# A change to a kernel

A Trainium2 kernel in raw Bass. Each change is traced through the code before it is run; then its result is given, and at the end why.

## The inputs

From the reference program:

~~~python
D_MODEL = 1024
BATCH = 1
SEQ = 512
DEPTH = 1
CHUNK = 64
HEAD_DIM = 64
N_HEADS_FOX = 8
N_HEADS_CHUNK = 8
WIDTH_FOX = N_HEADS_FOX * HEAD_DIM
WIDTH_CHUNK = N_HEADS_CHUNK * HEAD_DIM
LEFT_CHUNKS = 8
BAND_CHUNKS = LEFT_CHUNKS + 1
REL_CLIP = 128
Q_BLOCK = 128
D_FF = 2816
CONV_WIDTH = 3
LN_EPS = 1e-5
N_MOD = 6
PROJ_SIZES = (WIDTH_FOX, WIDTH_FOX, WIDTH_FOX, N_HEADS_FOX,
              WIDTH_CHUNK, WIDTH_CHUNK, WIDTH_CHUNK, D_MODEL, D_MODEL)
PROJ_COLS = sum(PROJ_SIZES)
N_META = 16
EPS = 1e-6
ATT_HEADS = 8
ATT_KV_HEADS = 2
ATT_HEAD_DIM = 64
WINDOW = 128
WINDOW_CHUNKS = WINDOW // CHUNK
GLA_HEADS = 4
GLA_DK = 64
GLA_DV = 128
GLA_GATE_RANK = 16
GLA_GATE_TEMP = 16.0
ATT_Q = ATT_HEADS * ATT_HEAD_DIM
ATT_KV = ATT_KV_HEADS * ATT_HEAD_DIM
GLA_QK = GLA_HEADS * GLA_DK
GLA_V = GLA_HEADS * GLA_DV
SPLITS = (ATT_Q, ATT_KV, ATT_KV, GLA_QK, GLA_QK, GLA_V, GLA_V, GLA_GATE_RANK, D_MODEL, D_MODEL)
_drawn_inputs = setup_inputs
def setup_inputs(seed=0):
    out = dict(first_inputs(seed))
    for name, value in second_inputs(seed + 1).items():
        if name != "x":
            out[name + "_2"] = value
    return out
def setup_inputs(seed=0):
    import zlib
    import numpy as np
    out = dict(_drawn_inputs(seed))
    spreads = {}
    factors = {'rel_bias': 4.532,
     'conv_b': 8.0,
     'b_ada': 5.327,
     'ln1_b': 4.207,
     'ln2_b': 4.463,
     'ffn1_norm_2': 5.965,
     'mix_norm_2': 4.459,
     'gla_gate_b_2': 4.647,
     'gla_out_norm_2': 23.419,
     'att_sinks_2': 64.0,
     'ffn2_norm_2': 21.76}
    for name, (base, spread) in spreads.items():
        noise = np.random.default_rng([zlib.crc32(name.encode()), seed]).standard_normal(out[name].shape)
        drawn = base * np.exp(spread * noise) if base else spread * noise
        out[name] = __import__('jax').numpy.asarray(drawn.astype(out[name].dtype))
    for name, factor in factors.items():
        out[name] = (out[name] * factor).astype(out[name].dtype)
    return out
~~~

## The kernel

This version passes the check below. Parts that the changes do not touch are left out, as marked.

~~~python
from contextlib import ExitStack
import concourse.bass as bass
from concourse import mybir
FP32 = mybir.dt.float32
F32R = mybir.dt.float32r
BF16 = mybir.dt.bfloat16
ACT = mybir.ActivationFunctionType
ALU = mybir.AluOpType
AX = mybir.AxisListType
P = 128
D = 1024
KT = D // P
SEQ = 512
META = 16
TOK = SEQ + META
HALF = TOK // 2
NB = SEQ // P
HEAD = 64
HEADS = 8
CHUNK = 64
D_FF = 2816
FT = D_FF // P
FH = FT // 2
# ... lines 24 to 29 stand in the diff
ADA_LOW = 4
ADA_WOVEN = ADA_FIRST + 2
ADA_BAND = ADA_FIRST + 8
ADA_PAIR = 6
# ... lines 34 to 37 left out
WC = KT * 2 * P
WF = KT // 2 * P
WG = KT * P
WD = FH * P
QSCALE = HEAD ** -0.5
VECS = [("b_ada", ADA), ("conv_w", 3 * 2 * FT), ("conv_b", 2 * FT), ("ln1_g", KT), ("ln1_b", KT),
        ("ln2_g", KT), ("ln2_b", KT), ("ffn1_norm", KT), ("mix_norm", KT), ("ffn2_norm", KT),
        ("final_norm", KT), ("gla_gate_b", 2), ("gla_out_norm", 1), ("sinks", HEADS), ("b_f", 1)]
VEC_AT = {name: sum(w for _, w in VECS[:i]) for i, (name, _) in enumerate(VECS)}
VEC_COLS = sum(w for _, w in VECS)
# ... lines 48 to 52 left out
FRONT = [("Q", 0, 2), ("K", 0, 4), ("V", 0, 0), ("Q", 1, 3), ("K", 1, 5), ("V", 1, 1),
# ... lines 54 to 65 left out
BACK = [("low", 0, 0), ("Q", 0, 72), ("Q", 1, 73), ("KV", 0, 74), ("gq", 0, 75), ("gk", 0, 76), ("gv", 0, 77),
# ... lines 67 to 69 left out
BACK_LEAD = 4
# ... lines 71 to 95 left out
        self.c, self.at, self.words, self.held, self.n = chunk, array_index, words, held, n_batches
def plan():
    stages, c, held, seen = {}, 0, [0, 0], {}
    for name, words, nb in STAGES:
# ... lines 100 to 106 left out
class At:
    def __init__(self, base, step=0, i=0):
        self.base, self.step, self.i = base, step, i
    def __add__(self, k):
        return At(self.base + k, self.step, self.i)
    @property
    def n(self):
        return self.step * self.i + self.base if self.step else self.base
    @property
    def half(self):
        return (self.step // 2) * self.i + self.base // 2 if self.step else self.base // 2
    @property
    def odd(self):
        return self.base % 2
def build_program(nc, wts, wfg, wlow, wdown, wada, cond, vecs, xT, metaT, gate_w, band_rel, cf, cb, cw, cs, out):
    st, words = plan()
    n_chunks = len(words)
    with ExitStack() as ctx:
# ... lines 125 to 127 left out
        def sem(name):
            if name not in sems:
                sems[name] = ctx.enter_context(nc.semaphore(name))
            return sems[name]
        W_raw = sb("W_raw", [P, 2, WC], FP32)
        W_hi = sb("W_hi", [P, 2, WC], F32R)
        with ExitStack() as over:
            W_first = sb("W_first", [P, 2, WC], FP32, over)
        W_lo = sb("W_lo", [P, 2, WC], F32R)
# ... lines 137 to 141 left out
        H_hi = sb("H_hi", [P, KT, TOK], F32R)
        with ExitStack() as over:
            SQ = sb("SQ", [P, KT, TOK], FP32, over)
        H_lo = sb("H_lo", [P, KT, TOK], F32R)
        T = sb("T", [P, 3 * 2 * TOK], FP32)
        V = sb("V", [P, VEC_COLS], FP32)
# ... lines 148 to 153 left out
        one = sb("one", [P, 1], FP32)
        RSC = sb("RSC", [P, NB + 1], FP32)
        stats = sb("stats", [P, 3 * UNITS], FP32)
        stat = stats[:, :].rearrange("p (s t) -> p s t", s=6)
# ... lines 158 to 164 stand in the diff
            G_lo = sb("G_lo", [P, FT, TOK], F32R, over)
        with ExitStack() as over:
            N1 = sb("N1", [P, KT, TOK], FP32, over)
# ... lines 168 to 173 left out
        with ExitStack() as over:
# ... lines 175 to 182 left out
            with ExitStack() as first:
                F = sb("F", [HEADS, 3, SEQ], FP32, first)
# ... lines 185 to 209 left out
        with ExitStack() as over:
# ... lines 211 to 222 left out
            RS = sb("RS", [P, TOK], FP32, over)
# ... lines 224 to 240 left out
        PS = ctx.enter_context(nc.psum_tensor("PS", [P, 8, 512], FP32))
        w_loaded = [sem("w_loaded0"), sem("w_loaded1")]
        w_hi, w_lo = sem("w_hi"), sem("w_lo")
        w_used = sem("w_used")
# ... lines 245 to 252 left out
        def halves(tile, tok):
            return tile.rearrange("p (a t) -> p a t", a=1 if tok == SEQ else 2)
# ... lines 255 to 286 left out
        def back_bank(b, m):
            return 2 * (b % 2) + m
        def back_halves(b):
            return PS[:, back_bank(b, 0):back_bank(b, 0) + 2, 0:HALF]
        def score_bank(t):
            return PS[:, 4 + t % 2, :]
        TURNED, PVOUT = 6, 7
# ... lines 294 to 306 left out
        class Norm:
# ... lines 308 to 310 left out
            def sem(self, what):
                return sem(f"{self.family}_{what}")
# ... lines 313 to 343 left out
            def outs(self, bank):
# ... lines 345 to 362 left out
        LN_IN, LN_1, LN_MID, LN_2, RMS_1, RMS_MIX, RMS_2, RMS_OUT = norms
# ... lines 364 to 379 left out
        def square_tile(k):
            slot = (k - 1) % 3 + 1 if k else 0
# ... lines 382 to 394 left out
        def retire(ins, s, b):
            return ins.then_inc(psum_free[b.odd], 1)
# ... lines 397 to 407 left out
        def walk(eng, split, s, n, per, body, after_first=None, ahead=False):
            end = s.c + n * per
            after = words[end] if end < n_chunks else 0
            def chunks_of_round(i, step, size_after, skip=False):
                for k in range(per):
                    nxt = At(s.c + k + 1, step, i)
                    size = s.words[0] if k < per - 1 else size_after
# ... lines 415 to 436 left out
        def _(sp):
# ... lines 438 to 469 left out
            def load_ada(g):
                t0, t1 = ADA_GROUPS[g]
# ... lines 472 to 496 left out
        def _(pool):
# ... lines 498 to 509 left out
            pool.wait_ge(sem("f_pv"), 2 * HEADS)
            small_load(X[:, :, META:TOK], xT, "x_again")
            small_load(X[:, :, 0:META], metaT, "x_again")
            def low_parts(n, source):
                for k in range(KT):
                    pool.wait_ge(*n.reach("rounded", k + 1))
                    hi = H_hi[:, k, n.at:n.at + n.tok].bitcast(FP32)
                    pool.wait_ge(sem("pair_whole"), k + 1)
                    nc.gpsimd.tensor_tensor(H_lo[:, k, n.at:n.at + n.tok], source(k), hi, ALU.subtract).then_inc(n.sem("done"), 1)
            low_parts(LN_MID, lambda k: N1[:, k, 0:SEQ])
            pool.wait_ge(w_used, st["back"].c)
# ... lines 521 to 526 left out
        def _(pe):
            def mm(*a, **kw):
                return nc.tensor.matmul(*a, **kw)
            def chunk_ready(c):
                pe.wait_ge(w_lo, (c + 1).n)
            def group_free(s, b):
                sm, v = free_at(s, b)
                if not (isinstance(v, int) and v == 0):
                    pe.wait_ge(sm, v)
            def tile_ready(ready, k):
                if ready is not None:
                    pe.wait_ge(*ready(k))
            def normed(n):
# ... lines 540 to 545 stand in the diff
                    a = off + n * stride
                    wh, wl = W_hi[:, slot, a:a + P], W_lo[:, slot, a:a + P]
                    for m, (w, x) in enumerate(((wh, act_hi), (wh, act_lo), (wl, act_hi))):
                        for o, (t0, tn) in outs:
                            last = mm(o, w, x[:, k, t0:t0 + tn], start=start and n == 0 and m == 0,
                                      stop=stop and n == len(ks) - 1 and m == 2)
                return last
            def token_tile(o, tok0, slot, off, stride, n_cols, ready=None):
                for k in range(KT):
                    tile_ready(ready, k)
# ... lines 556 to 564 left out
            def project(s, c, b, tok, at, act_hi=H_hi, act_lo=H_lo, tiles=2, ready=None, within_first=None,
# ... lines 566 to 568 left out
                if ready is not None:
# ... lines 570 to 577 left out
                    last.then_inc(w_used, 1)
# ... lines 579 to 589 left out
                last.then_inc(w_used, 1)
# ... lines 591 to 624 left out
            def front_values(phase):
                n, g, pair, _, i0 = unit(phase * NB)
# ... lines 627 to 708 left out
            def win_scores(t):
# ... lines 710 to 716 left out
                prev, own, _ = win_blocks(i)
# ... lines 718 to 726 left out
            def win_output(phase):
                c = phase % 2 * 2 * P
                outs = [PS[rows_of(half), PVOUT, c:c + 2 * P] for half in range(2)]
# ... lines 730 to 852 left out
            def down_last(s):
                def products(part, half, first, n):
                    ks = range(FH * half + first, FH * half + first + n)
# ... lines 856 to 880 left out
            def win_steps():
                for t in range(WIN_STEPS):
                    v = t - 3
                    if t == 1:
# ... lines 885 to 887 left out
                        for n in range(NB + 1):
                            t0 = META + n * P if n < NB else 0
# ... lines 890 to 903 left out
                            pe.wait_ge(sem("gate_raw"), 2)
# ... lines 905 to 919 left out
            def gla_keys():
# ... lines 921 to 923 left out
                for m in range(2):
                    for n in range(NB + 1):
                        t0 = META + n * P if n < NB else 0
# ... lines 927 to 939 left out
            def gla_scores(m):
# ... lines 941 to 944 left out
                for n in range(NB):
                    for hh in range(2):
                        r, t0 = rows_of(hh), META + n * P
# ... lines 948 to 950 left out
            def gla_out(m):
                bank = 6 - 2 * m
                pe.wait_ge(sem("am_ready"), 2 * m + 2)
                for n in range(NB):
# ... lines 955 to 957 left out
                    for c in (2 * n, 2 * n + 1):
                        for hh in range(2):
                            r, t0 = rows_of(hh), META + c * CHUNK
# ... lines 961 to 987 left out
            def back_tokens(s, k, b, blocks, off, n_cols, out_of):
# ... lines 989 to 991 left out
                for blk in blocks:
                    tok0 = META + blk * P if blk < NB else 0
                    for kt in range(KT):
                        a = kt * 2 * P + off
                        wh, wl = W_hi[:, c.odd, a:a + n_cols], W_lo[:, c.odd, a:a + n_cols]
                        xh, xl = H_hi[:, kt, tok0:tok0 + P], H_lo[:, kt, tok0:tok0 + P]
                        for m, (x, w) in enumerate(((xh, wh), (xh, wl), (xl, wh))):
                            if count % 2 == 0:
                                yield
# ... lines 1001 to 1010 stand in the diff
                        for half in range(2):
# ... lines 1012 to 1018 stand in the diff
                    def of(kt):
                        a = kt * stride + off
# ... lines 1021 to 1029 stand in the diff
                            last.then_inc(sem("back_part"), 1)
                elif what == "KV":
                    last = yield from back_features(s, k, b, weights(0, 2 * P))
                    last.then_inc(sem("back_part"), 1)
                    last = yield from back_features(s, k, b + 1, weights(P, 2 * P))
                elif what == "gv":
                    bank = back_bank(b, 0)
                    last = yield from back_tokens(s, k, b, (NB,), 0, 2 * P, lambda blk: PS[:, bank, 0:2 * P])
                    last.then_inc(sem("back_part"), 1)
                    main = back_bank(b + 1, 0)
                    last = yield from back_tokens(s, k, b + 1, range(NB), 0, 2 * P,
                                                  lambda blk: PS[:, main + blk // 2, blk % 2 * 256:blk % 2 * 256 + 256])
                else:
                    group_free(s, At(b))
                    for m in range(2):
                        for kt in range(KT):
                            wh, wl = weights(m * P, 2 * P)(kt)
                            xh, xl = H_hi[:, kt, META:TOK], H_lo[:, kt, META:TOK]
                            if k == 1 and m == 0 and kt == 5:
                                late_root(RMS_MIX)
                            for n, (w, x) in enumerate(((wh, xh), (wh, xl), (wl, xh))):
                                yield
# ... lines 1052 to 1059 stand in the diff
                        pe.wait_ge(sem("mix_const_loaded"), 48)
                        pe.wait_ge(*RMS_MIX.reach("deviation", 1))
# ... lines 1062 to 1068 stand in the diff
                    for _ in range(WIN_WOVEN[t]):
                        next(dense, None)
                for _ in dense:
                    pass
                dense = (mark for k in range(BACK_FIRST_GLA, len(BACK)) for mark in back_project(s, k))
                for t, _ in enumerate(gla_steps(s)):
                    for _ in range(GLA_WOVEN[t]):
                        next(dense, None)
                for _ in dense:
                    pass
            def merge_one(name, branches, outputs_ready):
                s = st[name]
                with pe.Fori(0, 2) as i:
                    for mp in range(2):
# ... lines 1083 to 1095 left out
                        last.then_inc(w_used, 1)
# ... lines 1097 to 1112 left out
            def down(name, tok, held):
                s = st[name]
                def tiles(i, step, n):
                    for b2 in range(n):
                        b = At(b2, 2 * step, i)
                        for half in range(2):
# ... lines 1119 to 1123 left out
                            ks = range(FH * half, FH * half + FH)
                            feature_tile(outs_of(b, 0, tok, 0), c.odd, 0, P, ks, G_hi, G_lo,
                                         start=half == 0, stop=half == 1).then_inc(w_used, 1)
# ... lines 1127 to 1132 left out
            pe.wait_ge(sem("consts"), 1)
            first_norm()
            first_projections()
            s = st["forget"]
# ... lines 1137 to 1144 stand in the diff
                for _ in front_project(s, k):
                    pass
            pe.wait_ge(sem("const_loaded"), 48)
            dense = (mark for k in range(LEAD, len(FRONT)) for mark in front_project(s, k))
            for t, _ in enumerate(front_steps()):
                for _ in range(WOVEN[t]):
                    next(dense, None)
            for _ in dense:
                pass
            merge_one("merge1", [(O_hi[:, 4 * br:4 * br + 4, :], O_lo[:, 4 * br:4 * br + 4, :]) for br in range(2)],
                      lambda: pe.wait_ge(sem("f_olo"), HEADS))
# ... lines 1156 to 1177 left out
        def _(act):
            def activate(*a, **kw):
                return nc.scalar.activation(*a, **kw)
            def split(c, size, free=False):
                act.wait_ge(w_loaded[c.odd], (c.half + 1) * 16)
                if not free and not (c.step == 0 and c.base < 2):
                    act.wait_ge(w_used, (c + -1).n)
                activate(W_hi[:, c.odd, 0:size], W_raw[:, c.odd, 0:size], ACT.Copy).then_inc(w_hi, 1)
            def used(c):
                act.wait_ge(w_used, (c + 1).n)
            def late_tile(n, k):
# ... lines 1189 to 1191 left out
                activate(H_hi[:, k, n.at:n.at + n.tok], n.src(k), ACT.Copy, scale=n.gain(k)).then_inc(n.sem("rounded"), 1)
# ... lines 1193 to 1237 left out
            def front_steps():
                for t in range(UNITS + 5):
                    u = t - 2
                    if 0 <= u < UNITS:
                        _, _, _, half, i = unit(u)
# ... lines 1243 to 1263 left out
            def front_out(s, k):
                what, g, _ = FRONT[k]
# ... lines 1266 to 1302 left out
            def back_logit():
                act.wait_ge(sem("z_ready"), 1)
                for m in range(2):
                    ins = activate(halves(TA[:, m, :], TOK), PS[:, 4 + 2 * m:6 + 2 * m, 0:HALF], ACT.Identity,
                                   bias=vec("gla_gate_b", m))
                ins.then_inc(sem("gate_raw"), 1)
# ... lines 1309 to 1336 left out
            def win_steps():
                for t in range(WIN_UNITS + 5):
# ... lines 1339 to 1341 left out
                    if 0 <= u < WIN_UNITS:
                        _, _, _, half, i = win_unit(u)
# ... lines 1344 to 1350 left out
                    if t < WIN_UNITS:
                        _, h, _, _, i = win_unit(t)
# ... lines 1353 to 1447 left out
            def up_first(name):
                s = st[name]
                def body(i, step, k):
# ... lines 1451 to 1457 left out
                    for m in range(2):
                        col = i * 2 + (k * FT + m)
                        activate((TA, TB)[k][:, m, 0:SEQ], PS[:, 4 * b.odd + 2 * m, :], ACT.Identity,
                                 bias=vec("conv_b", col), scale=vec("conv_w", col + 2 * 2 * FT)
# ... lines 1462 to 1494 left out
            def first_norm():
# ... lines 1496 to 1503 left out
                for two in range(KT // 2):
# ... lines 1505 to 1507 left out
                    for k in (2 * two, 2 * two + 1):
                        act.wait_ge(*n.reach("rounded", first_step(k, "tile")))
                        activate(H_hi[:, k, META:TOK], N2[:, k, 0:SEQ], ACT.Copy).then_inc(n.sem("rounded"), 1)
            def out_norm():
# ... lines 1512 to 1516 left out
                for part in range(2):
# ... lines 1518 to 1521 left out
                    activate(OUT_DEV[:, two], PS[:, two, 0], ACT.Sqrt, bias=eps_rms[:, :]).then_inc(n.sem("deviation"), 1)
            def pair_norm():
# ... lines 1524 to 1528 left out
                activate(SC[:, C_DEV1, :], SC[:, C_VAR1, :], ACT.Sqrt, bias=eps_ln[:, :]).then_inc(one_.sem("deviation"), 1)
                act.wait_ge(sem("norm_column"), COLUMNS["pair"] + 8)
                activate(SC[:, C_DEV2, :], SC[:, C_VAR2, :], ACT.Sqrt, bias=BS[:, 3:4]).then_inc(one_.sem("deviation"), 1)
                for k in range(KT):
                    act.wait_ge(*one_.reach("scaled", 2 * k + 2))
                    activate(H_hi[:, k, META:TOK], N1[:, k, 0:SEQ], ACT.Identity, bias=two.bias(k)).then_inc(two.sem("rounded"), 1)
                    activate(N1[:, k, 0:SEQ], N1[:, k, 0:SEQ], ACT.Identity, bias=two.bias(k)).then_inc(sem("pair_whole"), 1)
                    activate(one_.src(k), N2[:, k, 0:SEQ], ACT.Identity, bias=one_.bias(k))
            def scale_residual(name, n, per):
                s = st[name]
                def body(i, step, k):
                    if k == 0:
                        if name == "out1":
                            act.wait_ge(sem("x_again"), 32)
                        activate(X[:, bass.ds(i * (KT // n), KT // n), META:TOK], X[:, bass.ds(i * (KT // n), KT // n), META:TOK],
                                 ACT.Copy, scale=ALPHA).then_inc(sem(f"{name}_alpha"), 1)
# ... lines 1545 to 1553 left out
            for at in range(0, P, 32):
                ins = activate(PICK[at:at + HEADS, :], ident[0:HEADS, 0:HEADS], ACT.Copy)
            s = st["first"]
            for k in range(2):
                split(At(k + 2), words[k + 2], free=True)
            for k in range(2):
                front_out(s, k)
            act.wait_ge(w_loaded[0], 48)
# ... lines 1562 to 1569 stand in the diff
            activate(F[:, 1, :], F[:, 1, :], ACT.Ln, bias=one[0:HEADS, :]).then_inc(sem("gate_log"), 1)
            split(At(5), words[5])
            act.wait_ge(sem("fox_scan"), 1)
            for at in (0, HEAD):
                ins = activate(F2[at:at + HEADS, :], F[:, 2, :], ACT.Copy)
# ... lines 1575 to 1598 left out
            for k in range(4):
                split(At(s.c + k + 1), words[s.c + k + 1])
# ... lines 1601 to 1603 left out
                    late_squares(RMS_2, (2 * k, 2 * k + 1))
            up_second("up3", SEQ, RMS_2, (6, 7))
            only_split("down3", 4, 4)
            out_norm()
        @block.vector
        def _(dve):
# ... lines 1610 to 1615 stand in the diff
                dve.wait_ge(w_used, (c + 1).n)
            def late_tile(n, k):
                dve.wait_ge(*n.reach("rounded", k + 1))
                vector.scalar_tensor_tensor(out=H_lo[:, k, n.at:n.at + n.tok], in0=n.src(k), scalar=n.gain(k),
                                            in1=H_hi[:, k, n.at:n.at + n.tok].bitcast(FP32), op0=ALU.mult, op1=ALU.subtract
                                            ).then_inc(n.sem("done"), 1)
            def late_root(n, between=lambda: None):
                for step, (to, by, w) in enumerate(((0, 2, 2), (4, 6, 2), (0, 4, 2), (0, 1, 1))):
# ... lines 1624 to 1630 left out
                vector.reciprocal(RS[:, 0:n.tok], RS[:, 0:n.tok]).then_inc(n.sem("inverse"), 1)
                dve.wait_ge(*n.reach("inverse", 1))
            def add_square(k):
# ... lines 1634 to 1637 left out
                vector.tensor_tensor(square_tile(0), square_tile(0), square_tile(k), ALU.add).then_inc(n.sem("added"), 1)
            def mix_root():
# ... lines 1640 to 1642 left out
                vector.reciprocal(RS[:, :], RS[:, :]).then_inc(n.sem("inverse"), 1)
                dve.wait_ge(*n.reach("inverse", 1))
            def leave(n, k):
                dve.wait_ge(*n.reach("rounded", k + 1))
                hi = H_hi[:, k, n.at:n.at + n.tok].bitcast(FP32)
                lo = H_lo[:, k, n.at:n.at + n.tok]
                if n.bias is None:
                    ins = vector.tensor_tensor(lo, N2[:, k, 0:n.tok], hi, ALU.subtract)
                else:
                    ins = vector.scalar_tensor_tensor(out=lo, in0=N2[:, k, 0:n.tok], scalar=n.bias(k), in1=hi,
                                                      op0=ALU.add, op1=ALU.subtract)
                ins.then_inc(n.sem("done"), 1)
            def norm(n, between=lambda: None, before_scale=lambda: None, after_tile=lambda k: None):
                if n.center:
                    dve.wait_ge(*n.reach("mean", 1))
                    for k in range(KT):
                        vector.tensor_tensor(halves(n.centred(k), n.tok), halves(n.src(k), n.tok), n.spread(4),
                                             ALU.subtract).then_inc(n.sem("centred"), 1)
# ... lines 1661 to 1699 left out
            def front_rest(s, k):
                what, g, _ = FRONT[k]
# ... lines 1702 to 1709 left out
                if what == "Q":
                    ins = vector.scalar_tensor_tensor(out=QL[g][:, :, :], in0=src, scalar=QSCALE,
                                                      in1=QH[g][:, :, :].bitcast(FP32), op0=ALU.mult, op1=ALU.subtract)
                else:
                    ins = vector.tensor_tensor(KR[g][:, :, :], src, KH[g][:, :, :].bitcast(FP32), ALU.subtract)
# ... lines 1715 to 1717 left out
            def band_bias():
# ... lines 1719 to 1721 left out
                vector.tensor_tensor(BAND, BAND, BAND0[:, :].rearrange("p (h o) -> p h o", o=1).to_broadcast([P, HEADS, 2 * P]),
                                     ALU.subtract).then_inc(sem("band_near"), 1)
                dve.wait_ge(sem("band_near"), 2)
                vector.memset(BAND[CHUNK:P, :, P + CHUNK:2 * P], NEG).then_inc(sem("band_bias"), 1)
            def front_dense(s):
                ada = ADA_WOVEN
                for k in range(LEAD, len(FRONT)):
# ... lines 1729 to 1742 left out
                    if k == LEAD + 4:
                        dve.wait_ge(sem("band_hi"), 1)
                        for g in range(2):
                            h = slice(HEADS // 2 * g, HEADS // 2 * (g + 1))
                            vector.tensor_tensor(BAND_lo[g][:, :, :], BAND[:, h, :], BAND_hi[:, h, :].bitcast(FP32), ALU.subtract
                                                 ).then_inc(sem("band_lo"), 1)
                yield STEPS
# ... lines 1750 to 1756 stand in the diff
                b, g = BATCH_OF[k], BACK[k][1]
                bank = back_bank(b, 0)
                vector.tensor_tensor(dst[:, 2 * g:2 * g + 2, :], PS[:, bank:bank + 2, :], root_twice(), ALU.mult).then_inc(sem(done), 1)
# ... lines 1760 to 1762 left out
            def back_query(g):
                dve.wait_ge(sem("att_q_hi"), g + 1)
                vector.scalar_tensor_tensor(out=WQL[:, 2 * g:2 * g + 2, :], in0=GR[:, 2 * g:2 * g + 2, :], scalar=QSCALE,
                                            in1=WQH[:, 2 * g:2 * g + 2, :].bitcast(FP32), op0=ALU.mult, op1=ALU.subtract
                                            ).then_inc(sem("att_q_lo"), 1)
            def back_key(s, k):
                b = BATCH_OF[k]
                dve.wait_ge(sem("back_part"), PART_OF[k])
                vector.tensor_tensor(halves(KT_flat, TOK), back_halves(b), halves(RS[:, :], TOK), ALU.mult).then_inc(sem("att_k_raw"), 1)
                freed(k, "att_k_raw", 1)
            def back_key_low():
                dve.wait_ge(sem("att_k_hi"), 1)
                for at, tok, n in KEY_PIECES:
                    ins = vector.tensor_tensor(KWL[:, at:at + n], KT_flat[:, tok:tok + n], KWH[:, at:at + n].bitcast(FP32), ALU.subtract)
                ins.then_inc(sem("att_k_lo"), 1)
            def back_turned_value(s, k):
                b = BATCH_OF[k]
                used(At(s.c + k))
                vector.tensor_tensor(halves(VT[:, :], TOK), back_halves(b + 1), halves(RS[:, :], TOK), ALU.mult).then_inc(sem("att_v"), 1)
# ... lines 1782 to 1792 left out
            def back_abs():
                dve.wait_ge(sem("gate_raw"), 2)
# ... lines 1795 to 1797 left out
            def back_sums():
                dve.wait_ge(sem("gate_log"), 2)
                dve.wait_ge(sem("gate_min"), 2)
                vector.tensor_tensor(TA[:, :, :], TA[:, :, :], TB[:, :, :], ALU.subtract).then_inc(sem("gate_logsig"), 1)
# ... lines 1802 to 1807 left out
                for m in range(2):
# ... lines 1809 to 1811 left out
                    ins = vector.tensor_tensor(LL[:, m, META:TOK].rearrange("p (n c) -> p n c", c=CHUNK),
# ... lines 1813 to 1815 left out
            def back_decayed(s, k, m):
# ... lines 1817 to 1822 left out
                if BACK[k][0] == "gq":
                    dve.wait_ge(sem("factors"), 3)
                    ins = vector.scalar_tensor_tensor(out=halves(TA[:, m, :], TOK), in0=ps, scalar=HEAD ** -0.5,
                                                      in1=halves(TA[:, m, :], TOK), op0=ALU.mult, op1=ALU.mult)
                else:
                    vector.tensor_tensor(halves(TB[:, m, :], TOK), halves(TB[:, m, :], TOK), ps, ALU.mult)
                    ins = vector.tensor_tensor(halves(LL[:, m, :], TOK), halves(LL[:, m, :], TOK), ps, ALU.mult)
                retire(ins, s, At(b))
            def win_steps():
                for t in range(WIN_UNITS + 6):
# ... lines 1833 to 1838 left out
                    if t < WIN_UNITS:
                        _, h, _, _, i = win_unit(t)
# ... lines 1841 to 1875 left out
            def gla_steps():
                for t in range(GLA_STEPS):
                    if t == 0:
                        vector.memset(AM[:, :, :, :], 0.0).then_inc(sem("am_zero"), 1)
                    if t == 4:
                        dve.wait_ge(sem("kv_ready"), 1)
                        for n in range(GLA_CHUNKS):
                            for m in range(2):
# ... lines 1884 to 1886 left out
                                else:
                                    dve.wait_ge(sem("state_ready"), 2 * (n - 1) + m + 1)
                                    at = META + n * CHUNK - 1
                                    ins = vector.scalar_tensor_tensor(out=S[:, m, n, :], in0=S[:, m, n - 1, :],
# ... lines 1891 to 1933 left out
            def scaled_gate(s, k):
                what, g, _ = BACK[k]
# ... lines 1936 to 1957 left out
            def merge_one(name, m_hi, m_lo):
                s = st[name]
                dve.sem_inc(sem("merged_lo"), 1)
                def body(i, step, k):
# ... lines 1962 to 1964 left out
                    if part == 0:
                        if name == "merge2":
                            used(c)
                            for m in range(2):
                                ins = vector.tensor_tensor(TB[:, m, 0:SEQ], PS[:, 4 * b.odd + 2 * m, :], RS[:, META:TOK], ALU.mult)
# ... lines 1970 to 1976 left out
                    for m in range(2):
                        for br in range(2):
                            tile = (TA, TB)[br][:, m, 0:SEQ]
                            ins = vector.tensor_tensor(tile, tile, PS[:, 4 * b.odd + 2 * m + br, :], ALU.mult)
# ... lines 1981 to 1990 left out
            def residual_sum(name, tiles_per_batch, gain, tok, at):
                s = st[name]
                n, per = (2, 2) if tiles_per_batch == 2 else (4, 4)
                def body(i, step, k):
# ... lines 1995 to 2003 left out
                    for m in range(tiles_per_batch):
# ... lines 2005 to 2007 left out
                        if gain is None:
                            ins = vector.tensor_tensor(halves(x, tok), ps, halves(x, tok), ALU.add)
                        else:
                            g = 0.5 if gain == 0.5 else mod1[:, bass.ds(f + MODCOL[gain], 1)]
                            ins = vector.scalar_tensor_tensor(out=halves(x, tok), in0=ps, scalar=g, in1=halves(x, tok),
# ... lines 2013 to 2180 left out
            def up_first(name):
                s = st[name]
                dve.sem_inc(sem("hidden_prod"), 1)
                def body(i, step, k):
                    b = At(k, step, i)
                    tile = (TA, TB)[k]
                    for tap in (1, 2):
                        for m in range(2):
# ... lines 2189 to 2193 left out
                            ins = vector.scalar_tensor_tensor(
# ... lines 2195 to 2210 left out
            def up_second(name, tok, n):
                s = st[name]
                def body(i, step, k):
                    b = At(k, step, i)
                    used(At(s.c + k, step, i))
                    for m in range(2):
                        ins = vector.tensor_tensor(halves((TA, TB)[k][:, m, 0:tok], tok), pview(b, m, tok),
# ... lines 2218 to 2240 left out
            def first_modulation(g):
# ... lines 2242 to 2246 left out
                vector.tensor_scalar(first_mod(mod1, 1, g), first_mod(mod, 1, g), 1.0, None, ALU.add).then_inc(sem("mod_first"), 1)
                dve.wait_ge(sem("mod_first"), g + 1)
            def first_norm():
                n = LN_IN
                dve.sem_inc(w_lo, 2)
                for j in range(KT // 2):
                    dve.wait_ge(sem(f"x_loaded{j}"), 16)
                    vector.tensor_tensor(N2[:, j, 0:SEQ], n.src(2 * j), n.src(2 * j + 1), ALU.add).then_inc(sem("presummed"), 1)
                dve.wait_ge(*n.reach("mean", 1))
                for k in range(KT):
                    vector.tensor_tensor(n.src(k), n.src(k), PS[:, 4, :], ALU.subtract).then_inc(n.sem("centred"), 1)
# ... lines 2258 to 2275 left out
                for k in range(KT):
                    dve.wait_ge(*n.reach("rounded", first_step(k, "hi")))
                    vector.tensor_tensor(H_lo[:, k, META:TOK], N2[:, k, 0:SEQ], H_hi[:, k, META:TOK].bitcast(FP32), ALU.subtract
                                         ).then_inc(n.sem("done"), 1)
            def modulation(c0, c1, done):
# ... lines 2281 to 2284 left out
                vector.tensor_scalar(mod1[:, c0:c1], mod[:, c0:c1], 1.0, None, ALU.add).then_inc(sem(done), 1)
# ... lines 2286 to 2289 left out
            vector.memset(F2[:, :].bitcast(FP32), 0.0).then_inc(sem("consts"), 1)
            vector.memset(PICK[:, :].bitcast(FP32), 0.0).then_inc(sem("consts"), 1)
            first_norm()
            s = st["first"]
            dve.wait_ge(sem("first_quarter"), 1)
            for k in range(2):
                split(At(k + 2), words[k + 2])
            for k in range(2):
                front_rest(s, k)
            dve.wait_ge(w_used, 1)
            dve.wait_ge(sem("v_part"), 1)
            vector.tensor_tensor(W_lo[:, 0, WF:WC], W_raw[:, 0, WF:WC], W_hi[:, 0, WF:WC].bitcast(FP32), ALU.subtract)
# ... lines 2302 to 2307 stand in the diff
            take_ada(ADA_FIRST + 1, ADA_WOVEN)
            dve.wait_ge(sem("gate_log"), 1)
            dve.wait_ge(sem("gate_min"), 1)
            vector.tensor_tensor(F[:, 0, :], F[:, 0, :], F[:, 1, :], ALU.subtract).then_inc(sem("gate_logsig"), 1)
            dve.wait_ge(sem("gate_logsig"), 1)
            vector.tensor_tensor_scan(F[:, 2, :], one[0:HEADS, :].to_broadcast([HEADS, SEQ]), F[:, 0, :], 0.0,
                                      ALU.mult, ALU.subtract).then_inc(sem("fox_scan"), 1)
# ... lines 2315 to 2348 left out
            for k in range(4):
                split(At(s.c + k + 1), words[s.c + k + 1])
                used(At(s.c + k))
                for t in (2 * k, 2 * k + 1):
                    x = X[:, t, META:TOK]
                    vector.tensor_tensor(x, PS[:, 4 * (k % 2) + 2 * (t % 2), :], x, ALU.add).then_inc(sem("residual"), 1)
# ... lines 2355 to 2360 left out
def kernel(**inputs):
# ... lines 2362 to 2373 left out
    def features(x):
        return x.T.reshape(KT, P, -1).transpose(1, 0, 2)
# ... lines 2376 to 2383 left out
    (aq, ak, av, gq, gk, gv, gr, low, ga2, gb2) = np.split(w2, np.cumsum([512, 128, 128, 256, 256, 512, 512, RANK, D]), axis=1)
# ... lines 2385 to 2416 left out
    parts = {
# ... lines 2418 to 2422 left out
        "sinks": np.broadcast_to(a["att_sinks_2"][0], (P, HEADS)),
        "b_f": np.concatenate([a["b_f"][0], np.zeros(P - HEADS, f32)])[:, None],
    }
    rel = a["rel_bias"][0][:, 1:][:, ::-1]
    band_rel = np.concatenate([np.repeat(rel[:, :1], P - 1, axis=1), rel, rel[:, -1:]], axis=1)
    arrays = {
        "wts": np.stack(wts), "wfg": forget, "wlow": lowrank,
        "wdown": np.concatenate([down_chunks(a["w_down"][0]), down_chunks(a["ffn1_w_down_2"][0]),
# ... lines 2431 to 2437 stand in the diff
    nc = bacc.Bacc("TRN2", target_bir_lowering=False, num_devices=1)
    aps = {k: nc.dram_tensor(f"in_{k}", v.shape, mybir.dt.from_np(v.dtype), kind="ExternalInput").ap()
           for k, v in arrays.items()}
    out = nc.dram_tensor("out", (P, KT, SEQ), FP32, kind="ExternalOutput").ap()
# ... lines 2442 to 2444 left out
    return np.ascontiguousarray(y.transpose(2, 1, 0).reshape(1, SEQ, D))
~~~

## The check

Each version is built for the chip and then run in the instruction-level simulator with its race detector on. The run must end, and the outputs must be finite and agree with the reference within bounds. A version can fail by a data race, a semaphore race, a deadlock, NaN or inf, wrong values, a read of memory that it has not written, or a refusal by the build. The simulator fills memory that was never written with NaN and refuses most reads of bytes that still belong to an earlier tile.

## Change 1, to the kernel above

~~~diff
--- before.py
+++ after.py
@@ -24,6 +24,7 @@
 GLA_HEADS = 4
 GLA_CHUNKS = SEQ // CHUNK
 RANK = 16
+NARROW = {KT // 2 * P: (HEADS, 32), KT * P: (RANK, RANK)}
 ADA = 6 * KT
 ADA_FIRST = 2 * KT
 ADA_GROUPS = ((0, 2), (8, 10), (2, 4), (10, 12), (4, 6), (12, 14), (6, 8), (14, 16))
@@ -158,7 +159,7 @@
         fstat = stats[:, :].rearrange("p (s t) -> p s t", s=3)
         BAND = T[:, 0:2 * D].rearrange("p (h c) -> p h c", h=HEADS)
         TA, TB, TC = (T[:, n * 2 * TOK:(n + 1) * 2 * TOK].rearrange("p (m t) -> p m t", m=2) for n in range(3))
-        GW = TC[0:RANK, 1, 0:2 * P]
+        GW = TC[0:2 * RANK, 1, 0:2 * P]
         ident, exch, tri = CF[:, 0:P], CF[:, P:2 * P], CF[:, 2 * P:3 * P]
         with ExitStack() as over:
             G_hi = sb("G_hi", [P, FT, TOK], F32R, over)
@@ -540,6 +541,14 @@
                 return lambda k: n.reach("done", k + 1)
             def merged(name):
                 return lambda k: (sem("merged_lo"), MERGED[name] + k // 2 + 2 + (name == "merge2"))
+            def narrow_tile(outs, slot, ks, start, stop):
+                for n, k in enumerate(ks):
+                    w = W_hi[:, slot, n * P:(n + 1) * P]
+                    for m, x in enumerate((H_hi, H_lo)):
+                        for o, (t0, tn) in outs:
+                            last = mm(o, w, x[:, k, t0:t0 + tn], start=start and n == 0 and m == 0,
+                                      stop=stop and n == len(ks) - 1 and m == 1)
+                return last
             def feature_tile(outs, slot, off, stride, ks, act_hi, act_lo, start=True, stop=True, ready=None):
                 for n, k in enumerate(ks):
                     tile_ready(ready, k)
@@ -1001,10 +1010,21 @@
                             count += 1
                             last = mm(out_of(blk), x, w, start=kt == 0 and m == 0, stop=kt == KT - 1 and m == 2)
                 return last
-            def back_features(s, k, b, w_of, ready=None):
+            def back_low(s, ready):
+                c = At(s.c)
+                chunk_ready(c)
+                group_free(s, At(0))
+                for kt in range(KT):
+                    tile_ready(ready, kt)
+                    w = W_hi[:, c.odd, kt * P:(kt + 1) * P]
+                    for n, x in enumerate((H_hi, H_lo)):
+                        for half in range(2):
+                            last = mm(PS[:, back_bank(0, half), 0:HALF], w, x[:, kt, half * HALF:(half + 1) * HALF],
+                                      start=kt == 0 and n == 0, stop=kt == KT - 1 and n == 1)
+                last.then_inc(w_used, 1)
+            def back_features(s, k, b, w_of):
                 group_free(s, At(b))
                 for kt in range(KT):
-                    tile_ready(ready, kt)
                     wh, wl = w_of(kt)
                     for n, (w, x) in enumerate(((wh, H_hi), (wh, H_lo), (wl, H_hi))):
                         yield
@@ -1012,7 +1032,7 @@
                             last = mm(PS[:, back_bank(b, half), 0:HALF], w, x[:, kt, half * HALF:(half + 1) * HALF],
                                       start=kt == 0 and n == 0, stop=kt == KT - 1 and n == 2)
                 return last
-            def back_project(s, k, ready=None):
+            def back_project(s, k):
                 what, g, _ = BACK[k]
                 c, b = At(s.c + k), BATCH_OF[k]
                 def weights(off, stride):
@@ -1021,9 +1041,7 @@
                         return W_hi[:, c.odd, a:a + P], W_lo[:, c.odd, a:a + P]
                     return of
                 chunk_ready(c)
-                if what == "low":
-                    last = yield from back_features(s, k, b, weights(0, P), ready)
-                elif what in ("gq", "gk"):
+                if what in ("gq", "gk"):
                     for m in range(2):
                         last = yield from back_features(s, k, b + m, weights(m * P, 2 * P))
                         if m == 0:
@@ -1052,8 +1070,9 @@
                                 last = mm(PS[:, back_bank(b, m), :], w, x, start=kt == 0 and n == 0, stop=kt == KT - 1 and n == 2)
                 last.then_inc(w_used, 1)
             def back(s):
-                for k in range(BACK_LEAD):
-                    for _ in back_project(s, k, normed(RMS_MIX) if k == 0 else None):
+                back_low(s, normed(RMS_MIX))
+                for k in range(1, BACK_LEAD):
+                    for _ in back_project(s, k):
                         pass
                     if k == 1:
                         pe.wait_ge(*free_at(s, At(2)))
@@ -1062,7 +1081,7 @@
                         for m in range(2):
                             for half in range(2):
                                 last = mm(PS[:, 4 + 2 * m + half, 0:HALF], GW[:, m * P:(m + 1) * P],
-                                          TC[0:RANK, 0, half * HALF:(half + 1) * HALF], start=True, stop=True)
+                                          TC[0:2 * RANK, 0, half * HALF:(half + 1) * HALF], start=True, stop=True)
                         last.then_inc(sem("z_ready"), 1)
                 dense = (mark for k in range(BACK_LEAD, BACK_FIRST_GLA) for mark in back_project(s, k))
                 for t, _ in enumerate(win_steps()):
@@ -1137,8 +1156,7 @@
             for half in range(2):
                 c = At(s.c + half)
                 chunk_ready(c)
-                last = feature_tile([(score_bank(1), (META, SEQ))], c.odd, 0, P, range(4 * half, 4 * half + 4),
-                                    H_hi, H_lo, start=half == 0, stop=half == 1)
+                last = narrow_tile([(score_bank(1), (META, SEQ))], c.odd, range(4 * half, 4 * half + 4), half == 0, half == 1)
                 last.then_inc(w_used, 1)
             s = st["first"]
             for k in range(2, LEAD):
@@ -1562,8 +1580,7 @@
             activate(W_hi[:, 0, WF:WC], W_raw[:, 0, WF:WC], ACT.Copy).then_inc(sem("v_part"), 1)
             split(At(4), WF)
             used(At(3))
-            activate(F[:, 0, :], score_bank(1)[0:HEADS, :], ACT.Identity, bias=V[0:HEADS, VEC_AT["b_f"]:VEC_AT["b_f"] + 1]
-                     ).then_inc(sem("gate_raw"), 1)
+            activate(F[:, 1, :], score_bank(1)[32:32 + HEADS, :], ACT.Copy).then_inc(sem("gate_raw"), 1)
             act.wait_ge(sem("gate_abs"), 1)
             activate(F[:, 1, :], F[:, 1, :], ACT.Exp, scale=-1.0).then_inc(sem("gate_exp"), 1)
             act.wait_ge(sem("gate_exp"), 1)
@@ -1610,6 +1627,12 @@
             vector = nc.vector
             def split(c, size):
                 dve.wait_ge(w_hi, (c + 1).n)
+                if size in NARROW:
+                    n, at = NARROW[size]
+                    raw, hi = (w[:, c.odd, 0:size].rearrange("p (k n) -> p k n", n=P) for w in (W_raw, W_hi))
+                    vector.tensor_tensor(hi[:, :, at:at + n], raw[:, :, 0:n], hi[:, :, 0:n].bitcast(FP32), ALU.subtract
+                                         ).then_inc(w_lo, 1)
+                    return
                 vector.tensor_tensor(W_lo[:, c.odd, 0:size], W_raw[:, c.odd, 0:size],
                                      W_hi[:, c.odd, 0:size].bitcast(FP32), ALU.subtract).then_inc(w_lo, 1)
             def used(c):
@@ -1750,7 +1773,7 @@
                 front_rest(s, len(FRONT) - 1)
             def back_low(s):
                 used(At(s.c))
-                retire(vector.tensor_tensor(halves(TC[0:RANK, 0, :], TOK), PS[0:RANK, 0:2, 0:HALF], halves(RS[0:RANK, :], TOK), ALU.mult),
+                retire(vector.tensor_tensor(halves(TC[0:2 * RANK, 0, :], TOK), PS[0:2 * RANK, 0:2, 0:HALF], halves(RS[0:2 * RANK, :], TOK), ALU.mult),
                        s, At(0))
             def scaled_pair(s, k, dst, done):
                 used(At(s.c + k))
@@ -2302,6 +2325,9 @@
             split(At(4), WF)
             take_ada(ADA_FIRST, ADA_FIRST + 1)
             dve.wait_ge(sem("gate_raw"), 1)
+            vector.scalar_tensor_tensor(out=F[:, 0, :], in0=score_bank(1)[0:HEADS, :], scalar=V[0:HEADS, VEC_AT["b_f"]:VEC_AT["b_f"] + 1],
+                                        in1=F[:, 1, :], op0=ALU.add, op1=ALU.add).then_inc(sem("gate_sum"), 1)
+            dve.wait_ge(sem("gate_sum"), 1)
             vector.scalar_tensor_tensor(out=F[:, 1, :], in0=F[:, 0, :], scalar=-1.0, in1=F[:, 0, :], op0=ALU.mult,
                                         op1=ALU.max).then_inc(sem("gate_abs"), 1)
             vector.tensor_scalar(F[:, 0, :], F[:, 0, :], 0.0, None, ALU.min).then_inc(sem("gate_min"), 1)
@@ -2431,7 +2457,7 @@
                                  down_chunks(a["ffn2_w_down_2"][0])]),
         "wada": a["w_ada"][0].T.reshape(ADA, P, D), "cond": np.broadcast_to(a["c"][0], (P, D)),
         "vecs": np.concatenate([parts[n] for n, _ in VECS], axis=1),
-        "xT": features(a["x"][0]), "metaT": features(a["meta_tokens_2"]), "gate_w": a["gla_gate_w_2"][0],
+        "xT": features(a["x"][0]), "metaT": features(a["meta_tokens_2"]), "gate_w": np.concatenate([a["gla_gate_w_2"][0]] * 2),
         "band_rel": band_rel, "cf": cf, "cb": cb, "cw": cw, "cs": reset,
     }
     arrays = {k: np.ascontiguousarray(v) for k, v in arrays.items()}
~~~

### Trace

1. Hunks in order.
- `NARROW` maps size 512 to (8, 32) and size 1024 to (16, 16).
- `GW` grows from 16 to 32 partitions of `TC[:, 1, 0:256]`.
- `narrow_tile` is new: two products (hi and lo activations) against `W_hi` only.
- `back_low` on PE is new: banks 0 and 1, one `w_used` increment. `back_features` and `back_project` lose `ready` and the "low" arm.
- `back` calls `back_low`, then `range(1, BACK_LEAD)`. The gate matmul contracts over 32 rows.
- The forget stage calls `narrow_tile` into `score_bank(1)`, which is bank 5.
- ACT copies bank 5 rows 32:40 to `F[:, 1, :]` and increments `gate_raw`.
- DVE `split` gains a branch on `size in NARROW`: it writes `W_hi` and leaves `W_lo` alone.
- DVE `back_low` covers 32 rows.
- DVE adds a sum into `F[:, 0, :]` with new semaphore `gate_sum`.
- The host stacks `gate_w` twice, giving 32 rows.

2. The narrow branch for a forget chunk. With size 512, `rearrange("p (k n) -> p k n", n=P)` gives k = 4. For k = 0 the output is columns 32 to 39, for k = 1 160 to 167, for k = 3 416 to 423. The inputs are columns 0 to 7 of each block, so input and output are disjoint. `dve.wait_ge(w_hi, (c + 1).n)` follows ACT's rounding copy, so the two writes to `W_hi` are ordered. PE waits on `w_lo` in `chunk_ready`, which this write increments. A VectorE SBUF write with both SBUF inputs starting at partition 0 is legal. This closes.

3. Arithmetic of the forget gate. Output row r is weight column r, so rows 0 to 7 hold hi·(xh + xl) and rows 32 to 39 hold lo·(xh + xl). Their sum has the old three products plus lo·lo. `narrow_tile` starts at n = 0, m = 0 of half 0 and stops at n = 3, m = 1 of half 1, so one group spans both chunks. In half 1, `ks` is 4..7 while the weight index n is 0..3, matching the old enumeration with offset 0 and stride P. This closes.

4. Gate reading. ACT waits `used(At(3))`, then copies rows 32:40 to `F[0:8, 1]`. DVE waits `gate_raw` 1, then computes bank rows 0:8 + `b_f` + `F[:, 1, :]`. That has one PSUM tensor input, which the Trainium skill's PSUM page allows. ACT's access is complete through its semaphore, so the two engines do not collide. `gate_sum` reaches 1 and is waited before the absolute value. The overwrite of `F[:, 1, :]` also follows the sum. Who next writes bank 5, and on which wait, stands in omitted lines: had PE waited only on `gate_raw`, the added DVE read would be exposed. That stays open.

5. Low-rank stage. Size 1024 gives k = 8, with residuals in columns 16 to 31 of each block. PE runs 8·2·2 = 32 matmuls into banks 0 and 1, starting each bank at kt = 0, n = 0. DVE takes rows 0 to 31 scaled by `RS`. The gate matmul multiplies 32 rows by the doubled `gate_w`, so it adds hi and residual parts. Partition start 0 is legal. `w_used` gets one increment as before. The load of `GW` is in an omitted line, but view and host array both have 32 rows. This closes as far as printed.

6. Is every call with size 512 or 1024 really a narrow weight? The printed DVE sequence is `split(At(k + 2), words[k + 2])` for k = 0, 1, then `front_rest` twice, then `dve.wait_ge(w_used, 1)`, `dve.wait_ge(sem("v_part"), 1)`, `W_lo[:, 0, WF:WC] = W_raw - W_hi` on slot 0, then `split(At(4), WF)`. `WF = KT // 2 * P` = 4·128 = 512, which is a key of `NARROW`.

7. What is chunk 4? ACT waits `w_loaded[0]` for 48, the third step of 16 counted for slot 0, so chunks 0, 2 and 4. It copies `W_hi[:, 0, WF:WC]`, columns 512 to 2047, with increment `v_part`, then calls `split(At(4), WF)` for columns 0 to 511. Those two pieces make one 2048-column chunk. PE runs first projections, then two forget chunks, then `front_project(s, k)` from k = 2, and `FRONT[2]` is `("V", 0, 0)`. ACT waits `used(At(3))` before reading the forget result, which puts the forget pair at chunks 2 and 3. Chunk 4 is therefore a value projection with full 128-column blocks, whose first quarter is passed as size `WF`.

8. Effect on chunk 4. DVE evaluates `size in NARROW` as 512 in the dictionary, so it takes (8, 32). It overwrites `W_hi[:, 0, 32:40]`, `[160:168]`, `[288:296]` and `[416:424]` with residuals of columns 0 to 7 of each block. It returns after raising `w_lo` to 5, without writing `W_lo[:, 0, 0:512]`. `chunk_ready(At(4))` is satisfied, so nothing hangs; the value projection sees bad data.

9. What do bytes `W_lo[:, 0, 0:512]` hold then? `W_first` is allocated inside `with ExitStack() as over`, released, and `W_lo` of the same size is allocated next, so they share bytes. DVE starts with `dve.sem_inc(w_lo, 2)`, so chunks 0 and 1 are credited without a printed residual write. The waits on `first_quarter` before splitting chunks 2 and 3 (columns 0:512) and on `w_used` 1 before writing columns 512:2048 fit PE reading `W_first` until then. Formerly chunk 2's split was the first writer of `W_lo[:, 0, 0:512]`, and chunk 4's the second. After the change chunk 2 goes narrow and chunk 4 goes narrow, so neither writes there. The bytes still belong to `W_first`.

10. Does PE read them? The printed weight form is `W_lo[:, slot, a:a + P]` with `a = off + n * stride`, and the split of chunk 4 formerly filled `W_lo` for both pieces. The body of the value projection is in omitted lines. With `WC = KT * 2 * P`, any pass over the 2048 columns of the chunk includes columns 0 to 511. The residual product would read them on PE directly after the forget stage, before any attention step.

11. Could an omitted line write `W_lo` slot 0 first? The aliasing and the initial credit of 2 argue against it. Even then the residual of chunk 4 would be stale and its high weights damaged, which gives wrong values in place of a refused read.

12. Weighing. Certain on every schedule is that `split(At(4), WF)` takes the narrow branch. The first symptom is PE reading `W_lo[:, 0, 0:512]` while those bytes still belong to `W_first`, which the simulator refuses. Wrong values come second, if those bytes were owned by `W_lo` after all. An exposed read of bank 5 is only possible and would come later. The forecast is a read of another tile's data.

Verdict before the run: it reads memory that it has not written, or goes out of bounds (chance of passing: 3 in 100).

### Result

The version read memory that it had not written, or went out of bounds.

~~~text
RuntimeError: Attempt to read data for sbuf tensor W_lo (id: 9) accessed memory that's potentially conflicting with
  - W_first (line 127, 
~~~

## Trying a fix

Steps 6 to 9 found it: the message's `W_lo` bytes, conflicting with `W_first`, are `W_lo[:, 0, 0:512]`. `split(At(4), WF)` matches key 512 of `NARROW`, although chunk 4 is a full value projection. Its call has to opt out; forget chunks keep that key.

~~~diff
--- before.py
+++ after.py
@@ -1626,7 +1626,7 @@
         def _(dve):
             vector = nc.vector
-            def split(c, size):
+            def split(c, size, narrow=True):
                 dve.wait_ge(w_hi, (c + 1).n)
-                if size in NARROW:
+                if narrow and size in NARROW:
                     n, at = NARROW[size]
                     raw, hi = (w[:, c.odd, 0:size].rearrange("p (k n) -> p k n", n=P) for w in (W_raw, W_hi))
@@ -2323,5 +2323,5 @@
             dve.wait_ge(sem("v_part"), 1)
             vector.tensor_tensor(W_lo[:, 0, WF:WC], W_raw[:, 0, WF:WC], W_hi[:, 0, WF:WC].bitcast(FP32), ALU.subtract)
-            split(At(4), WF)
+            split(At(4), WF, narrow=False)
             take_ada(ADA_FIRST, ADA_FIRST + 1)
             dve.wait_ge(sem("gate_raw"), 1)
~~~

Chunk 4 again gets its residual in `W_lo[:, 0, 0:512]`, after `w_hi` 5, which follows PE's last use of `W_first` in slot 0, and its high weights stay whole. The `w_lo` count is unchanged, and no space is added. The remaining risk rests on left-out lines: the next writer of bank 5 against the added DVE read. It is likely sound. Chance of passing: 80 in 100.

The patched version passed the check.

The pass confirms that the forced narrow branch at chunk 4 was the fault; the patched version was not run on a chip. The message gives only the tensors `W_lo` and `W_first`: "`W_lo[:, 0, 0:512]`" comes from the code. The patch cures: it restores the residual write, adds no wait and keeps both narrow stages. The forecast's next writer of bank 5 rests on left-out lines.

## Why change 1 failed

The rule that decides is that the simulator refuses most reads of bytes that still belong to an earlier tile; it comes from the check's text. Before the change `split` wrote the residual of every size it was given to `W_lo`, so chunk 2's split took those bytes over from `W_first`, and chunk 4's split filled them again for its own weights. By the code a chip would be harmed as well: it would multiply by leftover `W_first` data, and 32 columns of `W_hi` would hold residuals of other columns. Not run.

The trace in hindsight. The forecast was right. Steps 6 to 9 decided it, and they hold. Step 10 rested on the left-out body of the value projection and step 9 partly on left-out first projections; the message confirms the pair of tensors, which also answers the doubt in step 11. Step 4 left open who next writes bank 5 after the added DVE read. The patched version keeps that read and `gate_sum`, and passed with the race detector on, so the simulator found no fault there; the closing wait is not printed.

To carry over. When a helper gains a special case keyed on a size, evaluate that key at every call, partial pieces of larger chunks included, and check that each buffer the new branch skips still has a writer before its next read.
